# A change to a kernel

A Trainium2 kernel in Tile. Each change is traced through the code before it is run; then its result is given, and at the end why.

## The inputs

From the reference program:

~~~python
D_MODEL = 1024
BATCH = 1
SEQ = 1024
DEPTH = 1
MIX_WIDTH = D_MODEL
ATT_WIDTH = MIX_WIDTH // 2
GMLP_WIDTH = MIX_WIDTH - ATT_WIDTH
ATT_HEAD_DIM = 64
N_ATT_HEADS = ATT_WIDTH // ATT_HEAD_DIM
N_GMLP_GROUPS = 8
GMLP_GROUP_DIM = GMLP_WIDTH // N_GMLP_GROUPS
CHUNK = 128
Q_BLOCK = 128
D_FF = 2816
CONV_WIDTH = 3
EPS = 1e-6
Q_END = ATT_WIDTH
K_END = 2 * ATT_WIDTH
V_END = 3 * ATT_WIDTH
U_END = V_END + GMLP_WIDTH
G_END = U_END + GMLP_WIDTH
IN_COLS = G_END + N_ATT_HEADS
kernel_name = "fox_gmlp_convffn_hybrid"
_drawn_inputs = setup_inputs
def setup_inputs(seed: int = 0) -> dict:
    key = jax.random.key(seed)
    ks = jax.random.split(key, 16)
    f32 = jnp.float32
    x = jax.random.normal(ks[0], (BATCH, SEQ, D_MODEL), f32)
    norm_mix_g = 1.0 + 0.02 * jax.random.normal(ks[1], (DEPTH, D_MODEL), f32)
    w_in = jax.random.normal(ks[2], (DEPTH, D_MODEL, IN_COLS), f32) * D_MODEL ** -0.5
    b_forget = 2.0 + 0.5 * jax.random.normal(ks[3], (DEPTH, N_ATT_HEADS), f32)
    gmlp_norm_g = 1.0 + 0.02 * jax.random.normal(ks[4], (DEPTH, GMLP_WIDTH), f32)
    w_spatial = jax.random.normal(ks[5], (DEPTH, N_GMLP_GROUPS, CHUNK, CHUNK), f32) * CHUNK ** -0.5
    b_spatial = 1.0 + 0.1 * jax.random.normal(ks[6], (DEPTH, N_GMLP_GROUPS, CHUNK), f32)
    w_out = jax.random.normal(ks[7], (DEPTH, MIX_WIDTH, D_MODEL), f32) * MIX_WIDTH ** -0.5
    norm_ffn_g = 1.0 + 0.02 * jax.random.normal(ks[8], (DEPTH, D_MODEL), f32)
    w_up = jax.random.normal(ks[9], (DEPTH, D_MODEL, 2 * D_FF), f32) * D_MODEL ** -0.5
    conv_w = jax.random.normal(ks[10], (DEPTH, CONV_WIDTH, 2 * D_FF), f32) * CONV_WIDTH ** -0.5
    conv_b = 0.01 * jax.random.normal(ks[11], (DEPTH, 2 * D_FF), f32)
    w_down = jax.random.normal(ks[12], (DEPTH, D_FF, D_MODEL), f32) * D_FF ** -0.5
    norm_final_g = 1.0 + 0.02 * jax.random.normal(ks[13], (D_MODEL,), f32)
    return {"x": x, "norm_mix_g": norm_mix_g, "w_in": w_in, "b_forget": b_forget,
            "gmlp_norm_g": gmlp_norm_g, "w_spatial": w_spatial, "b_spatial": b_spatial,
            "w_out": w_out, "norm_ffn_g": norm_ffn_g, "w_up": w_up, "conv_w": conv_w,
            "conv_b": conv_b, "w_down": w_down, "norm_final_g": norm_final_g}
def setup_inputs(seed=0):
    import zlib
    import numpy as np
    out = dict(_drawn_inputs(seed))
    spreads = {}
    factors = {'norm_mix_g': 3.543,
     'gmlp_norm_g': 8.0,
     'norm_ffn_g': 4.552,
     'conv_b': 22.153,
     'norm_final_g': 7.537}
    for name, (base, spread) in spreads.items():
        noise = np.random.default_rng([zlib.crc32(name.encode()), seed]).standard_normal(out[name].shape)
        drawn = base * np.exp(spread * noise) if base else spread * noise
        out[name] = __import__('jax').numpy.asarray(drawn.astype(out[name].dtype))
    for name, factor in factors.items():
        out[name] = (out[name] * factor).astype(out[name].dtype)
    return out
~~~

## The kernel

This version passes the check below. Parts that the changes do not touch are left out, as marked.

~~~python
from contextlib import ExitStack
import concourse.bass as bass
import concourse.tile as tile
from concourse import mybir
from concourse.masks import make_identity
from concourse._compat import with_exitstack
F32 = mybir.dt.float32
F32R = mybir.dt.float32r
BF16 = mybir.dt.bfloat16
AF = mybir.ActivationFunctionType
ALU = mybir.AluOpType
AX = mybir.AxisListType
P = 128
EPS = 1e-6
BIG = 3.0e38
# ... lines 16 to 32 stand in the diff
    ps1 = ExitStack()
    psa = ps1.enter_context(tc.tile_pool(name="psa", bufs=4, space=bass.MemoryType.PSUM))
    uid = [0]
    def nm(s):
        uid[0] += 1
# ... lines 38 to 45 stand in the diff
        return psa.tile([P, 512], F32, tag=FTAG, bufs=FB, name=nm("pf"))
    def sbank():
        return psa.tile([P, 512], F32, tag="s", name=nm("ps"))
    def f32(ap):
        return ap.bitcast(F32)
# ... lines 51 to 58 stand in the diff
    lim = cst.tile([P, 1], F32, name="lim")
    dve.memset(eps, EPS)
    dve.memset(one, 1.0)
    dve.memset(lim, BIG)
    ident = cst.tile([P, P], F32, name="ident")
    make_identity(nc, ident)
    identb = cst.tile([P, P], BF16, name="identb")
    dve.tensor_copy(identb, ident)
    maskb = cst.tile([P, P], BF16, name="maskb")
# ... lines 68 to 75 stand in the diff
    ncq = cst.tile([P, 8, 8], F32, name="ncq")
    qd = drm.tile([8, 2, 64, 1024], F32, name="qd")
# ... lines 78 to 84 stand in the diff
        if len(XTAG[k]) == 1:
            t = sb(XTAG[k][0], [P, 2, 1024], F32R)
            return t[:, 0, :], t[:, 1, :]
        return tuple(sb(g, [P, 1024], F32R) for g in XTAG[k])
    X = [None] * 8
    def load_x(k):
        xr = sb("raw", [P, 1024])
        X[k] = xtile(k)
        parts = [(0, 512), (512, 1024)] if k == 0 else [(0, 1024)]
        for a, b in parts:
            sp.dma_start(out=xr[:, a:b], in_=xT[k * P:(k + 1) * P, a:b])
        for a, b in parts:
            act.activation(X[k][0][:, a:b], xr[:, a:b], AF.Copy, scale=g1[:, k:k + 1])
            dve.scalar_tensor_tensor(out=X[k][1][:, a:b], in0=xr[:, a:b], scalar=g1[:, k:k + 1],
                                     in1=f32(X[k][0][:, a:b]), op0=ALU.mult, op1=ALU.subtract)
    def split_w(src, hl, hi_eng="act", lo_eng="dve"):
        h, l = hl
        if hi_eng == "act":
            act.copy(h, src)
        elif hi_eng == "pool":
            pool.tensor_copy(h, src)
        else:
            dve.tensor_copy(h, src)
        eng = dve if lo_eng == "dve" else pool
        eng.tensor_tensor(out=l, in0=src, in1=f32(h), op=ALU.subtract)
    def tm_block(bi, first, evac):
        banks = ([bank() for _ in range(BB)] + ([fbank()] if FTAG == 'f' else [])
                 + [sbank() for _ in range(4)])
        for kk in range(4):
            if first:
                load_x(2 * kk)
            wr = sb("raw", [P, 2, 512])
            whl = sb("whl", [P, 2, 2, 512], F32R)
            if first and kk == 0:
                for j in range(2):
                    sp.dma_start(out=wr[:, j, :], in_=wtm[bi, kk, :, j, :])
                    split_w(wr[:, j, :], (whl[:, 0, j, :], whl[:, 1, j, :]))
            else:
                sp.dma_start(out=wr, in_=wtm[bi, kk])
                split_w(wr, (whl[:, 0], whl[:, 1]))
            if first:
                load_x(2 * kk + 1)
            for j in range(2):
                k = 2 * kk + j
                for tt in range(8):
                    xs = slice(tt * P, (tt + 1) * P)
                    pe.matmul(banks[tt], X[k][0][:, xs], whl[:, 0, j, :], start=(k == 0), stop=False)
                    pe.matmul(banks[tt], X[k][0][:, xs], whl[:, 1, j, :], start=False, stop=False)
                    pe.matmul(banks[tt], X[k][1][:, xs], whl[:, 0, j, :], start=False, stop=(k == 7))
        for tt in range(8):
            evac(tt, banks[tt])
    def rstd_pass():
        for c in range(4):
            xa = sb("A", [P, 2, 1024])
            sp.dma_start(out=xa, in_=xtok[2 * c * P:(2 * c + 2) * P, :].rearrange("(j p) d -> p j d", p=P))
            for j in range(2):
                tt = 2 * c + j
                act.activation(xa[:, j, :], xa[:, j, :], AF.Square, accum_out=ss1[:, tt:tt + 1])
        act.activation(rstd1, ss1, AF.Sqrt, bias=eps[:, 0:1], scale=1.0 / 1024)
        dve.reciprocal(rstd1, rstd1)
    vgt = []
    def evac_vg(tt, ps):
        if tt % 4 == 0:
            vgt.append(sb("G", [P, 4, 512]))
        act.activation(vgt[tt // 4][:, tt % 4, :], ps, AF.Gelu_apprx_tanh, scale=rstd1[:, tt:tt + 1])
    ut = []
    def evac_u(tt, ps):
        if tt % 4 == 0:
            ut.append(sb("A", [P, 4, 512]))
        act.activation(ut[tt // 4][:, tt % 4, :], ps, AF.Gelu_apprx_tanh, scale=rstd1[:, tt:tt + 1])
    V = []
    def evac_v(tt, ps):
        if tt % 2 == 0:
            V.append(sb("V", [P, 2, 8, 2, 64], F32R))
        v = V[tt // 2]
        p3 = ps.rearrange("p (h d) -> p h d", h=8)
        act.activation(v[:, tt % 2, :, 0, :], p3, AF.Copy, scale=rstd1[:, tt:tt + 1])
        dve.scalar_tensor_tensor(out=v[:, tt % 2, :, 1, :], in0=p3, scalar=rstd1[:, tt:tt + 1],
                                 in1=f32(v[:, tt % 2, :, 0, :]), op0=ALU.mult, op1=ALU.subtract)
    pend = []
    tm_block(0, True, lambda tt, ps: pend.append((tt, ps)))
    rstd_pass()
    for tt, ps in pend:
        evac_vg(tt, ps)
    vgs = [None] * 4
    def gate_norm():
        gms = cst.tile([P, 64], F32, name="gms")
        gg = sb("raw", [P, 512])
        sp.dma_start(out=gg, in_=ggain.to_broadcast((P, 512)))
        for hf in range(2):
            sq = sb("G", [P, 4, 512])
            pool.tensor_tensor(out=sq, in0=vgt[hf], in1=vgt[hf], op=ALU.mult)
            dve.tensor_reduce(out=gms[:, hf * 32:(hf + 1) * 32],
                              in_=sq.rearrange("p t (g d) -> p (t g) d", d=64), axis=AX.X, op=ALU.add)
        act.activation(gms, gms, AF.Sqrt, bias=eps[:, 0:1], scale=1.0 / 64)
        dve.reciprocal(gms, gms)
        for c in range(4):
            vgs[c] = sb("H", [P, 2, 2, 8, 64], F32R)
        for hf in range(2):
            v3 = vgt[hf].rearrange("p t (g d) -> p (t g) d", d=64)
            dve.tensor_tensor(out=v3, in0=v3,
                              in1=gms[:, hf * 32:(hf + 1) * 32].unsqueeze(2).to_broadcast((P, 32, 64)),
# ... lines 187 to 189 left out
            for c in range(4):
                src = vgt[hf][:, :, c * P:(c + 1) * P].rearrange("p t (g d) -> p g t d", g=2)
                h = vgs[c][:, 0, :, hf * 4:hf * 4 + 4, :]
                l = vgs[c][:, 1, :, hf * 4:hf * 4 + 4, :]
                act.copy(h, src)
                dve.tensor_tensor(out=l, in0=src, in1=f32(h), op=ALU.subtract)
    gate_norm()
    tm_block(1, False, evac_u)
    rb = sb("G", [P, 1024])
    pst = bank()
    pe.transpose(pst[0:8, 0:P], rstd1, ident)
    rbt = sb("raw", [8, P])
    dve.tensor_copy(rbt, pst[0:8, 0:P])
    sp.dma_start(out=rbd, in_=rbt)
    sp.dma_start(out=rb, in_=rbd.rearrange("a b -> (a b)").unsqueeze(0).to_broadcast((P, 1024)))
    tm_block(2, False, evac_v)
    def forget():
        wf_sb = sb("raw", [P, 8, 8])
        sp.dma_start(out=wf_sb, in_=wf)
        sp.dma_start(out=bf_sb, in_=bfv)
        wf_hl = sb("raw", [P, 8, 64], F32R)
        pool.memset(f32(wf_hl), 0.0)
        dve.tensor_copy(wf_hl[:, :, 0:8], wf_sb)
        dve.tensor_tensor(out=wf_hl[:, :, 32:40], in0=wf_sb, in1=f32(wf_hl[:, :, 0:8]), op=ALU.subtract)
        z = sb("raw", [8, 1024])
        e = sb("raw", [8, 1024])
        for hf in range(2):
            ts_ = slice(hf * 512, hf * 512 + 512)
            ps = bank()
            for k in range(8):
                for s in range(2):
                    pe.matmul(ps[0:64, :], wf_hl[:, k, :], X[k][s][:, ts_], start=(k == 0 and s == 0),
                              stop=(k == 7 and s == 1))
            act.copy(z[:, ts_], ps[32:40, :])
            dve.tensor_tensor(out=z[:, ts_], in0=ps[0:8, :], in1=z[:, ts_], op=ALU.add)
        dve.tensor_tensor(out=z, in0=z, in1=rb[0:8, :], op=ALU.mult)
        dve.tensor_scalar(out=z, in0=z, scalar1=bf_sb[:, 0:1], scalar2=None, op0=ALU.add)
        dve.scalar_tensor_tensor(out=e, in0=z, scalar=-1.0, in1=z, op0=ALU.mult, op1=ALU.max)
        act.activation(e, e, AF.Exp, scale=-1.0)
        act.activation(e, e, AF.Ln, bias=one[0:8, 0:1])
        dve.tensor_scalar(out=z, in0=z, scalar1=-1.0, scalar2=0.0, op0=ALU.mult, op1=ALU.max)
        dve.tensor_tensor(out=z, in0=z, in1=e, op=ALU.add)
        dve.tensor_tensor_scan(out=e, data0=z, data1=z, initial=0.0, op0=ALU.add, op1=ALU.bypass)
        sp.dma_start(out=ncd, in_=e)
        ps = bank()
        for tt in range(8):
            pe.transpose(ps[:, tt * 8:(tt + 1) * 8], e[:, tt * P:(tt + 1) * P], ident[0:8, 0:8])
        dve.tensor_copy(ncq, ps[:, 0:64])
    forget()
    sgT = [None] * 4
    def spatial():
        wr = sb("raw", [P, 8, P])
        sp.dma_start(out=wr, in_=wsp)
        pool.affine_select(out=wr, in_=wr, pattern=[[0, 8], [1, P]], compare_op=ALU.is_ge,
                           fill=0.0, base=0, channel_multiplier=-1)
        ws = sb("whl", [P, 2, 8, P], F32R)
        split_w(wr, (ws[:, 0], ws[:, 1]))
        for g in range(8):
            c, j = g // 2, g % 2
            ps = bank()
# ... lines 250 to 252 left out
            for hf in range(2):
                u3 = ut[hf][:, :, g * 64:(g + 1) * 64]
                dve.scalar_tensor_tensor(out=u3, in0=ps[:, hf * 256:(hf + 1) * 256].rearrange("p (t d) -> p t d", d=64),
                                         scalar=bs[:, g:g + 1], in1=u3, op0=ALU.add, op1=ALU.mult)
        for c in range(4):
            sgT[c] = sb("G", [P, 2, 1024], F32R)
            for hf in range(2):
                ps = bank()
                for t in range(4):
                    pe.transpose(ps[:, t * P:(t + 1) * P], ut[hf][:, t, c * P:(c + 1) * P], ident)
                o = slice(hf * 512, hf * 512 + 512)
                act.copy(sgT[c][:, 0, o], ps)
                dve.tensor_tensor(out=sgT[c][:, 1, o], in0=ps, in1=f32(sgT[c][:, 0, o]), op=ALU.subtract)
    def qk_proj(p):
        for w in range(2):
            wr = sb("raw", [P, 1024])
            sp.dma_start(out=wr, in_=wqk[2 * p + w])
            whl = sb("whl", [P, 2, 1024], F32R)
            split_w(wr, (whl[:, 0], whl[:, 1]))
            pss = [sbank(), sbank()]
            for k in range(8):
                ks = slice(k * P, (k + 1) * P)
                for wi, xi in ((0, 0), (0, 1), (1, 0)):
                    for hf in range(2):
                        o = slice(hf * 512, hf * 512 + 512)
                        pe.matmul(pss[hf], whl[:, wi, ks], X[k][xi][:, o], start=(k == 0 and wi == 0 and xi == 0),
                                  stop=(k == 7 and wi == 1))
            st = sb("H", [P, 2, 1024])
            for hf in range(2):
                o = slice(hf * 512, hf * 512 + 512)
                dve.scalar_tensor_tensor(out=st[:, 1, o], in0=pss[hf], scalar=(-0.125 if w == 0 else 1.0),
                                         in1=rb[:, o], op0=ALU.mult, op1=ALU.mult)
            act.copy(st[:, 0, :].bitcast(F32R), st[:, 1, :])
            pool.tensor_tensor(out=st[:, 1, :], in0=st[:, 1, :], in1=st[:, 0, :], op=ALU.subtract)
            dst = qd if w == 0 else kd
            for j in range(2):
                sp.dma_start(out=dst[2 * p + j].rearrange("s d t -> d s t"), in_=st[j * 64:(j + 1) * 64])
    qk_proj(0)
    spatial()
    for p in range(1, 4):
# ... lines 293 to 299 stand in the diff
        A, B = sb("x1", [P, 1024], F32R), sb("x1", [P, 1024], F32R)
        nck, B2 = sb("x2", [P, 1024]), sb("x2", [P, 1024], F32R)
        sp.dma_start(out=f32(A), in_=qd[h].rearrange("s d t -> (s d) t"))
        sp.dma_start(out=f32(B), in_=kd[h].rearrange("s d t -> (s d) t"))
        sp.dma_start(out=nck, in_=ncd[h:h + 1, :].to_broadcast((P, 1024)))
        sp.dma_start(out=f32(B2[0:64, :]), in_=kd[h, 1])
        sp.dma_start(out=f32(B2[64:128, :]), in_=kd[h, 0])
        if hh == 0:
            attF[p] = sb("H", [P, 2, 1024])
        rs = sml.tile([P, 8], F32, tag="rs", name=nm("rs"))
        po = None
        tlow = sb("H", [P, 10 * P])
        for i in order:
            w1, w2 = (2 * i + 1) * P, (2 * i + 2) * P
            tp = tlow[:, 3 * i * P:3 * i * P + w1 + w2] if i < 2 else sb(TTAG[i], [P, w1 + w2])
            tj = (tp[:, 0:w1], tp[:, w1:w1 + w2])
            for jj in range(2):
                j = 2 * i + jj
                n = (j + 1) * P
                qs = slice(j * P, (j + 1) * P)
                t = tj[jj]
                pool.tensor_scalar(out=t, in0=nck[:, 0:n], scalar1=-1.0, scalar2=ncq[:, j, h:h + 1],
                                   op0=ALU.mult, op1=ALU.add)
                mn = sml.tile([P, 2], F32, tag="mn", name=nm("mn"))
                lo_ = lim[:, 0:1]
                for c in range(0, n, 512):
                    e = min(n, c + 512)
                    last = e == n
                    ps = sbank()
                    pe.matmul(ps[:, 0:e - c], A[:, qs], B[:, c:e], start=True, stop=False)
                    pe.matmul(ps[:, 0:e - c], A[:, qs], B2[:, c:e], start=False, stop=not last)
                    if last:
                        pe.matmul(ps[:, e - c - P:e - c], identb, maskb, start=False, stop=True)
                    m = mn[:, c // 512:c // 512 + 1]
                    dve.tensor_tensor_reduce(out=t[:, c:e], in0=ps[:, 0:e - c], in1=t[:, c:e], scale=1.0,
                                             scalar=lo_, op0=ALU.add, op1=ALU.min, accum_out=m)
                    lo_ = m
                act.activation(t, t, AF.Exp, bias=lo_, scale=-1.0, accum_out=rs[:, j:j + 1])
            for _ in range(FILL[4 * h + list(order).index(i)]):
                next(filler, None)
            if i % 2 == 0:
                po = bank()
            oc = (i % 2) * 256
            for k0 in range(0, 2 * i + 2, 2):
                pt = sb("pt", [P, 2, 512], F32R)
                ptr = bank()
                diag = k0 == 2 * i
                blocks = [(k0, 0, 0), (k0, 1, 128)] + ([(k0 + 1, 1, 256)] if diag else
                                                      [(k0 + 1, 0, 256), (k0 + 1, 1, 384)])
                w = 384 if diag else 512
                for k, jj, c in blocks:
                    pe.transpose(ptr[:, c:c + P], tj[jj][:, k * P:(k + 1) * P], ident)
                act.copy(pt[:, 0, 0:w], ptr[:, 0:w])
                dve.tensor_tensor(out=pt[:, 1, 0:w], in0=ptr[:, 0:w], in1=f32(pt[:, 0, 0:w]), op=ALU.subtract)
                for k in (k0, k0 + 1):
                    lhs = V[k // 2][:, k % 2, h, :, :].rearrange("p s d -> p (s d)")
                    half = k == 2 * i + 1
                    o = (k - k0) * 256
                    n = 128 if half else 256
                    oo = oc + (128 if half else 0)
                    for s in range(2):
                        pe.matmul(po[:, oo:oo + n], lhs, pt[:, s, o:o + n], start=(k == 0 and s == 0),
                                  stop=(s == 1 and half))
            if i % 2 == 1:
                hf = i // 2
                o = slice(hf * 512, hf * 512 + 512)
                r = slice(hh * 64, hh * 64 + 64)
                act.copy(attF[p][r, 0, o], po[64:128, :])
                dve.tensor_tensor(out=attF[p][r, 0, o], in0=po[0:64, :], in1=attF[p][r, 0, o], op=ALU.add)
        ptr = bank()
        rt = sb("t01", [8, P])
        dve.reciprocal(rs, rs)
        pe.transpose(ptr[0:8, 0:P], rs, ident)
        act.copy(rt, ptr[0:8, 0:P])
        sp.dma_start(out=rsd[h], in_=rt)
        sp.dma_start(out=attF[p][hh * 64:hh * 64 + 64, 1, :],
                     in_=rsd[h].rearrange("a b -> (a b)").unsqueeze(0).to_broadcast((64, 1024)))
        if hh == 1:
            attT[p] = sb("A" if p < 2 else "G", [P, 2, 1024], F32R)
            f = attF[p]
            pool.tensor_tensor(out=f[:, 0, :], in0=f[:, 0, :], in1=f[:, 1, :], op=ALU.mult)
# ... lines 381 to 558 stand in the diff
    x = g["x"][0]
    w_in = g["w_in"][0]
    kp = w_in.reshape(8, P, 2568)
    tm = np.stack([kp[:, :, 2048:2560], kp[:, :, 1536:2048], kp[:, :, 1024:1536]])
    tm = tm.reshape(3, 4, 2, P, 512).transpose(0, 1, 3, 2, 4)
    qk = np.stack([kp[:, :, (b % 2) * 512 + (b // 2) * P:(b % 2) * 512 + (b // 2 + 1) * P] for b in range(8)])
    qk = qk.transpose(0, 2, 1, 3).reshape(8, P, 1024)
    wf = kp[:, :, 2560:2568].transpose(1, 0, 2)
# ... lines 567 to 590 stand in the diff
~~~

## The check

Each version is built for the chip and then run in the instruction-level simulator with its race detector on. The run must end, and the outputs must be finite and agree with the reference within bounds. A version can fail by a data race, a semaphore race, a deadlock, NaN or inf, wrong values, a read of memory that it has not written, or a refusal by the build. The simulator fills memory that was never written with NaN and refuses most reads of bytes that still belong to an earlier tile. Tile gives a tile its slot at its first write; tiles of one tag take their slots in the order in which the code first writes them, while other ready work may be reordered; a deadlock over slots is found when the kernel is built.

## Change 1, to the kernel above

~~~diff
--- before.py
+++ after.py
@@ -16,17 +16,18 @@
 NFF = 22
 FILLS = [1, 2] * 10 + [2] + [0] * 11
 FCFG = ("b", 4, 4)
-C_G1, C_G2, C_GF, C_BS, C_CW = 0, 8, 16, 24, 32
+C_G1, C_BS, C_CW = 0, 8, 16
 C_CB = C_CW + 44 * 3
 C_N = C_CB + 44
 @with_exitstack
 def block_kernel(ctx: ExitStack, tc: tile.TileContext, xT, xtok, wtm, wqk, wf, cpk, bfv,
-                 ggain, wsp, wout, wup, wdn, outT):
+                 ggain, g2r, gfr, wsp, woa, wos, wup, wdn, out):
     nc = tc.nc
     act, dve, pool, pe, sp = nc.scalar, nc.vector, nc.gpsimd, nc.tensor, nc.sync
     cst = ctx.enter_context(tc.tile_pool(name="cst", bufs=1))
     sml = ctx.enter_context(tc.tile_pool(name="sml", bufs=4))
-    big = ctx.enter_context(tc.tile_pool(name="big", bufs=1))
+    early = tc.alloc_tile_pool(name="early", bufs=1)
+    late = tc.alloc_tile_pool(name="late", bufs=1, side="right")
     drm = ctx.enter_context(tc.tile_pool(name="drm", bufs=1, space=bass.MemoryType.DRAM))
     FILL = FILLS
     FTAG, FB, BB = FCFG
@@ -38,8 +39,9 @@
         return f"{s}_{uid[0]}"
     BUFS = {"at": 3, "x1": 4, "x2": 4, "t3": 1, "t2": 1, "t01": 1, "pt": 3, "V": 4, "H": 4, "G": 4, "A": 2,
             "whl": 2, "raw": 3}
+    LATE = ("A", "G", "whl", "raw", "pt")
     def sb(tag, shape, dt=F32):
-        return big.tile(shape, dt, tag=tag, bufs=BUFS[tag], name=nm(tag))
+        return (late if tag in LATE else early).tile(shape, dt, tag=tag, bufs=BUFS[tag], name=nm(tag))
     def bank():
         return psa.tile([P, 512], F32, tag="b", bufs=BB, name=nm("pb"))
     def fbank():
@@ -51,8 +53,6 @@
     cp = cst.tile([P, C_N], F32, name="cp")
     sp.dma_start(out=cp, in_=cpk)
     g1 = cp[:, C_G1:C_G1 + 8]
-    g2 = cp[:, C_G2:C_G2 + 8]
-    gf = cp[:, C_GF:C_GF + 8]
     bs = cp[:, C_BS:C_BS + 8]
     eps = cst.tile([P, 1], F32, name="eps")
     one = cst.tile([P, 1], F32, name="one")
@@ -68,8 +68,6 @@
     pool.memset(maskb, 0.0)
     pool.affine_select(out=maskb, in_=maskb, pattern=[[-1, P]], compare_op=ALU.is_ge,
                        fill=BIG, base=0, channel_multiplier=1)
-    ones = cst.tile([P, P], F32R, name="ones")
-    pool.memset(f32(ones), 1.0)
     bf_sb = cst.tile([8, 1], F32, name="bf_sb")
     rstd1 = cst.tile([P, 8], F32, name="rstd1")
     ss1 = cst.tile([P, 8], F32, name="ss1")
@@ -78,7 +76,9 @@
     kd = drm.tile([8, 2, 64, 1024], F32, name="kd")
     rbd = drm.tile([8, P], F32, name="rbd")
     ncd = drm.tile([8, 1024], F32, name="ncd")
-    hpd = drm.tile([4, P, 2, 1024], F32, name="hpd")
+    hpd = drm.tile([8, P, 1024], F32, name="hpd")
+    h2d = drm.tile([8, P, 1024], F32, name="h2d")
+    hx = drm.tile([NFF // 2, 7, P, 512], F32, name="hx")
     rsd = drm.tile([8, 8, P], F32, name="rsd")
     XTAG = [("x1", "x1"), ("x1", "x1"), ("x2", "x2"), ("x2", "x2"), ("t3",), ("t2",), ("t01", "pt"), ("pt", "pt")]
     def xtile(k):
@@ -293,7 +293,6 @@
         qk_proj(p)
     attT = [None] * 4
     attF = [None] * 4
-    hT = [None] * 4
     TTAG = ["t01", "t01", "t2", "t3"]
     def att_head(h, order=(0, 1, 2, 3)):
         p, hh = h // 2, h % 2
@@ -381,178 +380,317 @@
             act.copy(attT[p][:, 0, :], f[:, 0, :])
             pool.tensor_tensor(out=attT[p][:, 1, :], in0=f[:, 0, :], in1=f32(attT[p][:, 0, :]), op=ALU.subtract)
     def sg_out():
-        for dp in range(4):
-            wr = sb("raw", [P, 2, 512])
-            sp.dma_start(out=wr, in_=wout[1, dp])
-            whl = sb("whl", [P, 2, 2, 512], F32R)
-            split_w(wr, (whl[:, 0], whl[:, 1]), "act", "pool")
-            for j in range(2):
-                D = 2 * dp + j
-                hs = sb("raw", [P, 1024])
-                sp.dma_start(out=hs, in_=xT[D * P:(D + 1) * P, :])
-                for hf in range(2):
-                    o = slice(hf * 512, hf * 512 + 512)
-                    ps = fbank()
-                    for k in range(4):
-                        ks = slice(k * P, (k + 1) * P)
-                        pe.matmul(ps, whl[:, 0, j, ks], sgT[k][:, 0, o], start=(k == 0), stop=False)
-                        pe.matmul(ps, whl[:, 0, j, ks], sgT[k][:, 1, o], start=False, stop=False)
-                        pe.matmul(ps, whl[:, 1, j, ks], sgT[k][:, 0, o], start=False, stop=(k == 3))
-                    dve.tensor_tensor(out=hs[:, o], in0=ps, in1=hs[:, o], op=ALU.add)
-                    if hf == 1:
-                        sp.dma_start(out=hpd[dp, :, j, :], in_=hs)
-                    yield
+        for hf in range(2):
+            o = slice(hf * 512, hf * 512 + 512)
+            whs = []
+            for kp in range(2):
+                wr = sb("raw", [P, 2, 512])
+                sp.dma_start(out=wr, in_=wos[hf, kp])
+                whl = sb("whl", [P, 2, 2, 512], F32R)
+                split_w(wr, (whl[:, 0], whl[:, 1]), "act", "pool")
+                whs.append(whl)
+            for tt in range(8):
+                ts_ = slice(tt * P, (tt + 1) * P)
+                hs = sb("raw", [P, 512])
+                sp.dma_start(out=hs, in_=xtok[ts_, o])
+                ps = fbank()
+                for k in range(4):
+                    w = whs[k // 2]
+                    pe.matmul(ps, sgT[k][:, 0, ts_], w[:, 0, k % 2, :], start=(k == 0), stop=False)
+                    pe.matmul(ps, sgT[k][:, 0, ts_], w[:, 1, k % 2, :], start=False, stop=False)
+                    pe.matmul(ps, sgT[k][:, 1, ts_], w[:, 0, k % 2, :], start=False, stop=(k == 3))
+                dve.tensor_tensor(out=hs, in0=ps, in1=hs, op=ALU.add)
+                sp.dma_start(out=hpd[tt, :, o], in_=hs)
+                yield
     filler = sg_out()
     for h in range(8):
         att_head(h)
-    xn = [None] * 8
+    for _ in filler:
+        pass
     wo = []
-    for dp in range(4):
-        wr = sb("raw", [P, 2, 512])
-        sp.dma_start(out=wr, in_=wout[0, dp])
-        whl = sb("whl" if dp < 2 else "V", [P, 2, 2, 512], F32R)
+    for k in range(4):
+        wr = sb("raw", [P, 1024])
+        sp.dma_start(out=wr, in_=woa[k])
+        whl = sb("whl" if k < 2 else "G", [P, 2, 1024], F32R)
         split_w(wr, (whl[:, 0], whl[:, 1]), "act", "pool")
         wo.append(whl)
-    for dp in range(4):
-        hT[dp] = sb("H", [P, 2, 1024])
-        sp.dma_start(out=hT[dp], in_=hpd[dp])
-    def row_rstd(acc, hl, rrow, n, ps):
-        act.copy(hl[0], acc)
-        dve.tensor_tensor(out=hl[1], in0=acc, in1=f32(hl[0]), op=ALU.subtract)
-        pe.matmul(ps[:, 0:n], ones, hl[0], start=True, stop=False)
-        pe.matmul(ps[:, 0:n], ones, hl[1], start=False, stop=True)
-        act.activation(rrow, ps[:, 0:n], AF.Sqrt, bias=eps[:, 0:1], scale=1.0 / 1024)
-        dve.reciprocal(rrow, rrow)
-    nt = sb("G", [P, 4, 512])
-    nt2 = sb("G", [P, 4, 512], F32R)
-    for hf in range(2):
-        o = slice(hf * 512, hf * 512 + 512)
-        acc = nt[:, hf, :]
-        for D in range(8):
-            dp, j = D // 2, D % 2
+    g2b = cst.tile([P, 1024], F32, name="g2b")
+    sp.dma_start(out=g2b, in_=g2r.to_broadcast((P, 1024)))
+    ss2 = cst.tile([P, 8], F32, name="ss2")
+    early.release()
+    upl = tc.alloc_tile_pool(name="upl", bufs=1, reuse_waits="tile")
+    xtp = tc.alloc_tile_pool(name="xtp", bufs=1, reuse_waits="tile")
+    XB = {}
+    for n in ("B11", "B21"):
+        XB[n] = upl.tile([P, 2, 4, 512], F32R, tag="x" + n, name="x" + n)
+    def ut_(pool_, tag, shape, dt, bufs):
+        return pool_.tile(shape, dt, tag=tag, bufs=bufs, name=nm(tag))
+    xt = {n: xtp.tile([P, 4, 512], F32, tag="xt" + n, name="xt" + n) for n in ("B11", "B21", "B12", "B22")}
+    h2 = [None] * 8
+    def wout(tt):
+        ts_ = slice(tt * P, (tt + 1) * P)
+        h2[tt] = sb("pt", [P, 1024])
+        sp.dma_start(out=h2[tt], in_=hpd[tt])
+        for hf in range(2):
+            o = slice(hf * 512, hf * 512 + 512)
             ps = bank()
             for k in range(4):
-                ks = slice(k * P, (k + 1) * P)
-                pe.matmul(ps, wo[dp][:, 0, j, ks], attT[k][:, 0, o], start=(k == 0), stop=False)
-                pe.matmul(ps, wo[dp][:, 0, j, ks], attT[k][:, 1, o], start=False, stop=False)
-                pe.matmul(ps, wo[dp][:, 1, j, ks], attT[k][:, 0, o], start=False, stop=(k == 3))
-            hv = hT[dp][:, j, o]
-            dve.tensor_tensor(out=hv, in0=ps, in1=hv, op=ALU.add)
-            if D == 0:
-                act.activation(acc, hv, AF.Square)
+                pe.matmul(ps, attT[k][:, 0, ts_], wo[k][:, 0, o], start=(k == 0), stop=False)
+                pe.matmul(ps, attT[k][:, 0, ts_], wo[k][:, 1, o], start=False, stop=False)
+                pe.matmul(ps, attT[k][:, 1, ts_], wo[k][:, 0, o], start=False, stop=(k == 3))
+            dve.tensor_tensor(out=h2[tt][:, o], in0=ps, in1=h2[tt][:, o], op=ALU.add)
+        sp.dma_start(out=h2d[tt], in_=h2[tt])
+        sq = sb("raw", [P, 1024])
+        act.activation(sq, h2[tt], AF.Square, accum_out=ss2[:, tt:tt + 1])
+        r = ss2[:, tt:tt + 1]
+        act.activation(r, r, AF.Sqrt, bias=eps[:, 0:1], scale=1.0 / 1024)
+        dve.reciprocal(r, r)
+        dve.scalar_tensor_tensor(out=h2[tt], in0=h2[tt], scalar=r, in1=g2b, op0=ALU.mult, op1=ALU.mult)
+    def flip(tt):
+        half = "1" if tt < 4 else "2"
+        c = (tt % 4) * P
+        for kh in range(2):
+            ps = sbank()
+            for j in range(4):
+                k = 4 * kh + j
+                pe.transpose(ps[:, j * P:(j + 1) * P], h2[tt][:, k * P:(k + 1) * P], ident)
+            dst = xt["B%d%s" % (kh + 1, half)][:, :, c:c + P]
+            p3 = ps.rearrange("p (k t) -> p k t", k=4)
+            if kh == 0:
+                act.copy(dst, p3)
             else:
-                act.activation(nt[:, 2, :], hv, AF.Square)
-                dve.tensor_tensor(out=acc, in0=acc, in1=nt[:, 2, :], op=ALU.add)
-        rrow = nt[:, hf, :]
-        row_rstd(acc, (nt2[:, 2 * hf, :], nt2[:, 2 * hf + 1, :]), rrow, 512, bank())
-        for D in range(8):
-            if hf == 0:
-                xn[D] = xtile(D)
-            hv = hT[D // 2][:, D % 2, o]
-            tmp = sb("raw", [P, 512])
-            dve.scalar_tensor_tensor(out=tmp, in0=hv, scalar=g2[:, D:D + 1], in1=rrow, op0=ALU.mult, op1=ALU.mult)
-            act.copy(xn[D][0][:, o], tmp)
-            eng = dve if D % 2 else pool
-            eng.tensor_tensor(out=xn[D][1][:, o], in0=tmp, in1=f32(xn[D][0][:, o]), op=ALU.subtract)
+                dve.tensor_copy(dst, p3)
+    def xsplit(n, src):
+        act.copy(XB[n][:, 0], src)
+        dve.tensor_tensor(out=XB[n][:, 1], in0=src, in1=f32(XB[n][:, 0]), op=ALU.subtract)
+    for tt in range(8):
+        wout(tt)
+        if tt >= 1:
+            flip(tt - 1)
+        if tt == 4:
+            xsplit("B11", xt["B11"])
+            xsplit("B21", xt["B21"])
+    flip(7)
     ps1.close()
-    psd = ctx.enter_context(tc.tile_pool(name="psd", bufs=2, space=bass.MemoryType.PSUM))
-    psb = ctx.enter_context(tc.tile_pool(name="psb", bufs=4, space=bass.MemoryType.PSUM))
-    def bank():
-        return psb.tile([P, 512], F32, tag="b", name=nm("pb"))
-    def dbl():
-        return psd.tile([P, 1024], F32, tag="d", name=nm("pd"))
-    acts = [None] * NFF
-    wds = [None] * NFF
-    def up(i):
-        ca = sb("A", [P, 2, 1024])
-        whls = []
-        for s in range(2):
-            wr = sb("raw", [P, 1024])
-            sp.dma_start(out=wr, in_=wup[i, s])
-            whl = sb("V", [P, 2, 1024], F32R)
-            split_w(wr, (whl[:, 0], whl[:, 1]), "act", "pool")
-            whls.append(whl)
-        pss = [dbl(), dbl()]
-        def mm(s, k, hf):
+    late.release()
+    upr = tc.alloc_tile_pool(name="upr", bufs=1, side="right", reuse_waits="tile")
+    for n in ("T2", "T3", "T1", "T4", "B22"):
+        XB[n] = upr.tile([P, 2, 4, 512], F32R, tag="x" + n, name="x" + n)
+    psu = tc.alloc_tile_pool(name="psu", bufs=2, space=bass.MemoryType.PSUM, reuse_waits="tile")
+    def combos():
+        b11, b12, b21, b22 = (xt[n] for n in ("B11", "B12", "B21", "B22"))
+        dve.tensor_tensor(out=b11, in0=b11, in1=b12, op=ALU.subtract)
+        xsplit("B22", b22)
+        dve.tensor_tensor(out=b12, in0=b22, in1=b12, op=ALU.subtract)
+        dve.tensor_tensor(out=b22, in0=b22, in1=b11, op=ALU.add)
+        xsplit("T2", b22)
+        xsplit("T3", b12)
+        xsplit("T1", b11)
+        pool.tensor_tensor(out=b21, in0=b22, in1=b21, op=ALU.subtract)
+        xsplit("T4", b21)
+    def product(ps, w, xb, first, last):
+        n = 0
+        for k in range(4):
             ks = slice(k * P, (k + 1) * P)
-            o = slice(hf * 512, hf * 512 + 512)
             for wi, xi in ((0, 0), (0, 1), (1, 0)):
-                pe.matmul(pss[s][:, o], whls[s][:, wi, ks], xn[k][xi][:, o], start=(k == 0 and wi == 0 and xi == 0),
-                          stop=(k == 7 and wi == 1))
-        def conv(s):
-            ps = pss[s]
-            ch = s * NFF + i
-            c = ca[:, s, :]
-            w = [cp[:, C_CW + ch * 3 + t:C_CW + ch * 3 + t + 1] for t in range(3)]
-            act.activation(c, ps, AF.Identity, bias=cp[:, C_CB + ch:C_CB + ch + 1], scale=w[2])
-            dve.scalar_tensor_tensor(out=c[:, 1:1024], in0=ps[:, 0:1023], scalar=w[1], in1=c[:, 1:1024],
-                                     op0=ALU.mult, op1=ALU.add)
-            dve.scalar_tensor_tensor(out=c[:, 2:1024], in0=ps[:, 0:1022], scalar=w[0], in1=c[:, 2:1024],
-                                     op0=ALU.mult, op1=ALU.add)
-        if i == 0:
-            for hf in range(2):
-                for s in range(2):
-                    for k in range(8):
-                        mm(s, k, hf)
-            conv(0)
-            conv(1)
+                pe.matmul(ps, w[:, wi, ks], xb[:, xi, k, :], start=(first and n == 0), stop=(n == 11),
+                          skip_group_check=True)
+                n += 1
+    def upw(i):
+        wr = ut_(upl, "wr", [P, 4, 512], F32, 2)
+        sp.dma_start(out=wr, in_=wup[i])
+        a21, a22, a11, a12 = (wr[:, j, :] for j in range(4))
+        s = [ut_(upl, "sg", [P, 512], F32, 5) for _ in range(4)]
+        pool.tensor_tensor(out=s[0], in0=a21, in1=a22, op=ALU.add)
+        pool.tensor_tensor(out=s[1], in0=s[0], in1=a11, op=ALU.add)
+        pool.tensor_tensor(out=s[2], in0=a21, in1=a11, op=ALU.add)
+        pool.tensor_tensor(out=s[3], in0=s[1], in1=a12, op=ALU.add)
+        out = {}
+        for n, src in (("A11", a11), ("S2", s[1]), ("A12", a12), ("S3", s[2]), ("S1", s[0]), ("A22", a22), ("S4", s[3])):
+            t = ut_(upl, "wh", [P, 2, 512], F32R, 9)
+            split_w(src, (t[:, 0], t[:, 1]))
+            out[n] = t
+        return out
+    def psq(tag):
+        return psu.tile([P, 512], F32, tag=tag, name=nm("q" + tag))
+    HID = [None] * NFF
+    def up_a(i, w):
+        qa = psq("a")
+        x1 = ut_(pst_[0], "u", [P, 512], F32, 5)
+        ha = ut_(pst_[0], "h", [P, 1024], F32, 2)
+        product(qa, w["A11"], XB["B11"], True, True)
+        act.copy(x1, qa)
+        return qa, x1, ha
+    def up_a2(i, w, st):
+        qa, x1, ha = st
+        product(qa, w["A12"], XB["B21"], False, True)
+        act.copy(ha[:, 0:512], qa)
+    def conv(h, c, ch):
+        w = [cp[:, C_CW + ch * 3 + t:C_CW + ch * 3 + t + 1] for t in range(3)]
+        act.activation(c, h, AF.Identity, bias=cp[:, C_CB + ch:C_CB + ch + 1], scale=w[2])
+        dve.scalar_tensor_tensor(out=c[:, 1:1024], in0=h[:, 0:1023], scalar=w[1], in1=c[:, 1:1024],
+                                 op0=ALU.mult, op1=ALU.add)
+        dve.scalar_tensor_tensor(out=c[:, 2:1024], in0=h[:, 0:1022], scalar=w[0], in1=c[:, 2:1024],
+                                 op0=ALU.mult, op1=ALU.add)
+    def up_b(i, w, st, early_a2):
+        qa, x1, ha = st
+        pp = pst_[0]
+        qb = psq("b")
+        product(qb, w["S2"], XB["T2"], True, True)
+        u2 = ut_(pp, "u", [P, 512], F32, 5)
+        dve.tensor_tensor(out=u2, in0=qb, in1=x1, op=ALU.subtract)
+        if not early_a2:
+            up_a2(i, w, st)
+        qc = psq("c")
+        product(qc, w["S3"], XB["T3"], True, True)
+        u3 = ut_(pp, "u", [P, 512], F32, 5)
+        dve.tensor_tensor(out=u3, in0=u2, in1=qc, op=ALU.subtract)
+        qd_ = psq("d")
+        product(qd_, w["S1"], XB["T1"], True, True)
+        hg = ut_(pp, "h", [P, 1024], F32, 2)
+        dve.tensor_tensor(out=hg[:, 512:1024], in0=u3, in1=qd_, op=ALU.subtract)
+        product(qc, w["A22"], XB["T4"], False, True)
+        dve.tensor_tensor(out=hg[:, 0:512], in0=u2, in1=qc, op=ALU.subtract)
+        cg = ut_(pp, "cg", [P, 1024], F32, 1)
+        conv(hg, cg, NFF + i)
+        act.activation(cg, cg, AF.Silu)
+        product(qd_, w["S4"], XB["B22"], False, True)
+        dve.tensor_tensor(out=ha[:, 512:1024], in0=qd_, in1=u2, op=ALU.subtract)
+        ca = ut_(pp, "ca", [P, 1024], F32, 3)
+        conv(ha, ca, i)
+        dve.tensor_tensor(out=ca, in0=ca, in1=cg, op=ALU.mult)
+        HID[i] = ca
+        p_ = i // 2
+        if i % 2 == 0:
+            sp.dma_start(out=hx[p_, 0], in_=ca[:, 0:512])
         else:
-            for s in range(2):
-                for k in range(8):
-                    for hf in range(2):
-                        mm(s, k, hf)
-                conv(s)
-        act.activation(ca[:, 1, :], ca[:, 1, :], AF.Silu)
-        dve.tensor_tensor(out=ca[:, 0, :], in0=ca[:, 0, :], in1=ca[:, 1, :], op=ALU.mult)
-        a = sb("G", [P, 2, 1024], F32R)
-        acts[i] = a
-        split_w(ca[:, 0, :], (a[:, 0, :], a[:, 1, :]))
-        wr = sb("raw", [P, 1024])
-        sp.dma_start(out=wr, in_=wdn[i * P:(i + 1) * P, :])
-        whl = sb("whl", [P, 2, 1024], F32R)
-        split_w(wr, (whl[:, 0], whl[:, 1]), "act", "pool")
-        wds[i] = whl
-    def down(i0, hfs=(0, 1), after=None):
-        ffs = (i0, i0 + 1)
-        order = [(D, hf) for D in range(8) for hf in hfs]
-        for D, hf in order:
-            o = slice(hf * 512, hf * 512 + 512)
-            ds_ = slice(D * P, (D + 1) * P)
-            ps = bank()
-            n = 0
-            for f in ffs:
-                for wi, xi in ((0, 0), (0, 1), (1, 0)):
-                    pe.matmul(ps, wds[f][:, wi, ds_], acts[f][:, xi, o], start=(n == 0), stop=(n == 5))
+            sp.dma_start(out=hx[p_, 1], in_=ca[:, 0:512])
+            sp.dma_start(out=hx[p_, 2], in_=ca[:, 512:1024])
+            e, o = HID[i - 1], ca
+            s = [ut_(pp, "hs", [P, 512], F32, 3) for _ in range(4)]
+            dve.tensor_tensor(out=s[0], in0=e[:, 512:1024], in1=o[:, 512:1024], op=ALU.add)
+            dve.tensor_tensor(out=s[1], in0=s[0], in1=e[:, 0:512], op=ALU.add)
+            dve.tensor_tensor(out=s[2], in0=e[:, 0:512], in1=e[:, 512:1024], op=ALU.add)
+            dve.tensor_tensor(out=s[3], in0=s[1], in1=o[:, 0:512], op=ALU.add)
+            for j in range(4):
+                sp.dma_start(out=hx[p_, 3 + j], in_=s[j])
+    W0 = upw(0)
+    combos()
+    xtp.release()
+    pst_ = [tc.alloc_tile_pool(name="pst", bufs=1, reuse_waits="tile")]
+    W1 = upw(1)
+    sts = []
+    for i, w in ((0, W0), (1, W1)):
+        st = up_a(i, w)
+        sts.append(st)
+        up_a2(i, w, st)
+    up_b(0, W0, sts[0], True)
+    up_b(1, W1, sts[1], True)
+    for i in range(2, NFF):
+        w = upw(i)
+        up_b(i, w, up_a(i, w), False)
+    upr.release()
+    pst_[0].release()
+    upl.release()
+    psu.release()
+    dn = ctx.enter_context(tc.tile_pool(name="dn", bufs=1, reuse_waits="tile"))
+    psd = ctx.enter_context(tc.tile_pool(name="psd", bufs=1, space=bass.MemoryType.PSUM, reuse_waits="tile"))
+    NP = NFF // 2
+    gfb = dn.tile([P, 1024], F32, name="gfb")
+    ssf = dn.tile([P, 8, 2], F32, name="ssf")
+    banks = [psd.tile([P, 512], F32, name="k%d" % j) for j in range(8)]
+    def dt_(tag, shape, dt, bufs):
+        return dn.tile(shape, dt, tag=tag, bufs=bufs, name=nm(tag))
+    wd = [dn.tile([P, 4, 512], F32, name="wd%d" % p_) for p_ in range(NP)]
+    y = [None] * 8
+    XI = {"A11": 0, "A12": 1, "A22": 2, "S1": 3, "S2": 4, "S3": 5, "S4": 6}
+    def wload(p_, b):
+        sp.dma_start(out=wd[p_][:, b, :], in_=wdn[(2 * p_ + b // 2) * P:(2 * p_ + b // 2 + 1) * P, (b % 2) * 512:(b % 2) * 512 + 512])
+    def dprod(xn_, wsrc, bk, first, wb=None):
+        for p_ in range(NP):
+            xr = dt_("xr", [P, 512], F32, 4)
+            sp.dma_start(out=xr, in_=hx[p_, XI[xn_]])
+            if wb is not None:
+                wload(p_, wb)
+            xh = dt_("xh", [P, 2, 512], F32R, 4)
+            split_w(xr, (xh[:, 0], xh[:, 1]))
+            src = wsrc(p_)
+            wh = dt_("wh", [P, 2, 512], F32R, 4)
+            split_w(src, (wh[:, 0], wh[:, 1]))
+            for m in range(4):
+                ms = slice(m * P, (m + 1) * P)
+                n = 0
+                for xi, wi in ((0, 0), (0, 1), (1, 0)):
+                    pe.matmul(banks[bk + m], xh[:, xi, ms], wh[:, wi, :], start=(first and p_ == 0 and n == 0),
+                              stop=(p_ == NP - 1 and n == 2), skip_group_check=True)
                     n += 1
-            hv = hT[D // 2][:, D % 2, o]
-            dve.tensor_tensor(out=hv, in0=ps, in1=hv, op=ALU.add)
-            if after is not None:
-                after(D, hf, hv)
-    up(0)
-    up(1)
-    for g in range(NFF // 2):
-        if g + 1 < NFF // 2:
-            up(2 * g + 2)
-        if g < NFF // 2 - 1:
-            down(2 * g)
-            up(2 * g + 3)
-    nt = sb("V", [P, 4, 512])
-    nt2 = sb("V", [P, 4, 512], F32R)
-    for hf in range(2):
-        o = slice(hf * 512, hf * 512 + 512)
-        acc = nt[:, hf, :]
-        def after(D, hf, hv):
-            if D == 0:
-                act.activation(acc, hv, AF.Square)
-            else:
-                act.activation(nt[:, 2, :], hv, AF.Square)
-                dve.tensor_tensor(out=acc, in0=acc, in1=nt[:, 2, :], op=ALU.add)
-        down(NFF - 2, (hf,), after)
-        row_rstd(acc, (nt2[:, 2 * hf, :], nt2[:, 2 * hf + 1, :]), acc, 512, bank())
-        for D in range(8):
-            hv = hT[D // 2][:, D % 2, o]
-            dve.scalar_tensor_tensor(out=hv, in0=hv, scalar=gf[:, D:D + 1], in1=acc, op0=ALU.mult, op1=ALU.mult)
-            sp.dma_start(out=outT[D * P:(D + 1) * P, o], in_=hv)
+    def blk(b):
+        return lambda p_: wd[p_][:, b, :]
+    def t1(p_):
+        d = wd[p_]
+        pool.tensor_tensor(out=d[:, 0, :], in0=d[:, 0, :], in1=d[:, 1, :], op=ALU.subtract)
+        return d[:, 0, :]
+    def t2(p_):
+        d = wd[p_]
+        pool.tensor_tensor(out=d[:, 0, :], in0=d[:, 3, :], in1=d[:, 0, :], op=ALU.add)
+        return d[:, 0, :]
+    def t3(p_):
+        d = wd[p_]
+        pool.tensor_tensor(out=d[:, 1, :], in0=d[:, 3, :], in1=d[:, 1, :], op=ALU.subtract)
+        return d[:, 1, :]
+    def t4(p_):
+        d = wd[p_]
+        pool.tensor_tensor(out=d[:, 2, :], in0=d[:, 0, :], in1=d[:, 2, :], op=ALU.subtract)
+        return d[:, 2, :]
+    lo, hi = slice(0, 512), slice(512, 1024)
+    dprod("A11", blk(0), 0, True, 0)
+    x1 = [dt_("x1", [P, 512], F32, 4) for _ in range(4)]
+    x3 = [dt_("x3", [P, 512], F32, 4) for _ in range(4)]
+    u2 = [dt_("u2", [P, 512], F32, 4) for _ in range(4)]
+    for m in range(4):
+        act.copy(x1[m], banks[m])
+    dprod("S4", blk(3), 4, True, 3)
+    sp.dma_start(out=gfb, in_=gfr.to_broadcast((P, 1024)))
+    for tt in range(8):
+        y[tt] = dn.tile([P, 1024], F32, name="y%d" % tt)
+        sp.dma_start(out=y[tt], in_=h2d[tt])
+    for m in range(4):
+        act.copy(x3[m], banks[4 + m])
+    dprod("A12", blk(2), 0, False, 2)
+    for m in range(4):
+        dve.tensor_tensor(out=y[m][:, lo], in0=banks[m], in1=y[m][:, lo], op=ALU.add)
+        act.activation(u2[m], y[m][:, lo], AF.Square, accum_out=ssf[:, m, 0:1])
+    for p_ in range(NP):
+        wload(p_, 1)
+    dprod("S1", t1, 4, False)
+    for m in range(4):
+        dve.tensor_tensor(out=x3[m], in0=x3[m], in1=banks[4 + m], op=ALU.subtract)
+        dve.tensor_tensor(out=y[m][:, hi], in0=banks[4 + m], in1=y[m][:, hi], op=ALU.add)
+        pool.tensor_tensor(out=y[4 + m][:, hi], in0=y[4 + m][:, hi], in1=x3[m], op=ALU.add)
+    dprod("S2", t2, 0, True)
+    def finish(tt, sq):
+        r = ssf[:, tt, 0:1]
+        dve.tensor_tensor(out=r, in0=r, in1=ssf[:, tt, 1:2], op=ALU.add)
+        act.activation(r, r, AF.Sqrt, bias=eps[:, 0:1], scale=1.0 / 1024)
+        dve.reciprocal(r, r)
+        dve.scalar_tensor_tensor(out=y[tt], in0=y[tt], scalar=r, in1=gfb, op0=ALU.mult, op1=ALU.mult)
+        sp.dma_start(out=out[tt * P:(tt + 1) * P, :], in_=y[tt])
+    for m in range(4):
+        dve.tensor_tensor(out=u2[m], in0=banks[m], in1=x1[m], op=ALU.subtract)
+        pool.tensor_tensor(out=y[m][:, hi], in0=y[m][:, hi], in1=u2[m], op=ALU.subtract)
+        act.activation(x1[m], y[m][:, hi], AF.Square, accum_out=ssf[:, m, 1:2])
+        finish(m, None)
+        pool.tensor_tensor(out=y[4 + m][:, lo], in0=y[4 + m][:, lo], in1=u2[m], op=ALU.add)
+    dprod("S3", t3, 4, True)
+    for m in range(4):
+        dve.tensor_tensor(out=u2[m], in0=u2[m], in1=banks[4 + m], op=ALU.subtract)
+        pool.tensor_tensor(out=y[4 + m][:, hi], in0=y[4 + m][:, hi], in1=u2[m], op=ALU.add)
+        act.activation(x3[m], y[4 + m][:, hi], AF.Square, accum_out=ssf[:, 4 + m, 1:2])
+    dprod("A22", t4, 4, False)
+    for m in range(4):
+        dve.tensor_tensor(out=y[4 + m][:, lo], in0=y[4 + m][:, lo], in1=banks[4 + m], op=ALU.subtract)
+        act.activation(x3[m], y[4 + m][:, lo], AF.Square, accum_out=ssf[:, 4 + m, 0:1])
+        finish(4 + m, None)
 def layouts(inp):
     import numpy as np
     g = {n: np.asarray(a) for n, a in inp.items()}
@@ -567,24 +705,26 @@
     cw = g["conv_w"][0].reshape(3, 44, P).transpose(2, 1, 0).reshape(P, 132)
     cb = g["conv_b"][0].reshape(44, P).T
     col = lambda v: v.reshape(8, P).T
-    cpk = np.concatenate([col(g["norm_mix_g"][0]), col(g["norm_ffn_g"][0]), col(g["norm_final_g"]),
-                          g["b_spatial"][0].T, cw, cb], axis=1)
-    wo = g["w_out"][0].reshape(2, 4, P, 4, 2, P).transpose(0, 3, 2, 4, 1, 5).reshape(2, 4, P, 2, 512)
-    wu = g["w_up"][0].reshape(8, P, 2, NFF, P).transpose(3, 2, 1, 0, 4).reshape(NFF, 2, P, 1024)
+    cpk = np.concatenate([col(g["norm_mix_g"][0]), g["b_spatial"][0].T, cw, cb], axis=1)
+    w_out = g["w_out"][0]
+    woa = w_out[:512].reshape(4, P, 1024)
+    wos = w_out[512:].reshape(2, 2, P, 2, 512).transpose(3, 0, 2, 1, 4)
+    wu = g["w_up"][0].reshape(2, 4, P, 2, NFF, P).transpose(4, 2, 3, 0, 1, 5)[:, :, ::-1].reshape(NFF, P, 4, 512)
     r = {"xT": x.T, "xtok": x, "wtm": tm, "wqk": qk, "wf": wf, "cpk": cpk,
          "bfv": g["b_forget"][0].reshape(8, 1), "ggain": g["gmlp_norm_g"][0].reshape(1, 512),
-         "wsp": g["w_spatial"][0].transpose(2, 0, 1), "wout": wo, "wup": wu, "wdn": g["w_down"][0]}
+         "g2r": g["norm_ffn_g"][0].reshape(1, 1024), "gfr": g["norm_final_g"].reshape(1, 1024),
+         "wsp": g["w_spatial"][0].transpose(2, 0, 1), "woa": woa, "wos": wos, "wup": wu, "wdn": g["w_down"][0]}
     return {n: np.ascontiguousarray(a) for n, a in r.items()}
 def kernel(**inputs):
     import numpy as np
     import concourse.bacc as bacc
     from concourse.bass_utils import run_bass_kernel_spmd
     arrays = layouts(inputs)
-    nc = bacc.Bacc("TRN2", target_bir_lowering=False, num_devices=1)
+    nc = bacc.Bacc("TRN2", target_bir_lowering=False, num_devices=1, dynamic_dma_scratch_size=1024)
     args = {n: nc.dram_tensor(n, a.shape, mybir.dt.from_np(a.dtype), kind="ExternalInput").ap()
             for n, a in arrays.items()}
-    args["outT"] = nc.dram_tensor("outT", (1024, 1024), F32, kind="ExternalOutput").ap()
+    args["out"] = nc.dram_tensor("out", (1024, 1024), F32, kind="ExternalOutput").ap()
     with tile.TileContext(nc) as tc:
         block_kernel(tc, **args)
     r = run_bass_kernel_spmd(nc, [arrays], core_ids=[0])
-    return np.ascontiguousarray(r.results[0]["outT"].T)[None]
+    return np.ascontiguousarray(r.results[0]["out"])[None]
~~~

### Trace

1. Hunks in order.
- Constants: `C_N` shrinks to 192 columns. Signature: `g2r`, `gfr`, `woa`, `wos`, `out`. Pool `big` becomes `early` (left) and `late` (right: A, G, whl, raw, pt).
- `g2`, `gf`, `ones` go. `hpd` is reshaped; `h2d` and `hx` are new.
- `sg_out` makes token-major tiles from `wos`.
- Tail: `wo`, `g2b`, `ss2`; pools `upl`, `xtp`, `upr`, `psu`, `pst`; a seven-product up-projection per `i` (tags wr, sg, wh, u, h, cg, ca, hs; banks a, b, c, d).
- Down-projection: pools `dn`, `psd`, eight banks, seven `dprod` passes.
- `layouts`: `woa`, `wos`, `wup`; scratch set to 1024; output no longer transposed.

2. Does the attention phase still fit? Early: x1 16, x2 16, t3 8, t2 8, t01 4, V 32, H 32 = 116 KiB. Late: A 16, G 32, whl 16, raw 12, pt 12 = 88 KiB. Together 208896 bytes. `cst` is 768+512+256+256, six 32-byte tiles, 256+256, 4096 and 32 = 6624; `sml` is 256. The sum is 215776, against roughly 229376-1024, so about 228,200, if the scratch argument counts bytes per partition. It fits.

3. Space in the later phases. `upl`: 32 (two x tiles) + 16 (wr) + 10 (sg) + 36 (wh) = 94 KiB, or 96256 bytes. `xtp` is 32768. With late 90112 and 6880 the sum is 226016, about 2,200 bytes below the limit. Then `upr` 81920 + `upl` 96256 + `pst` (u 10, h 8, cg 4, ca 12, hs 6 = 40 KiB, 40960) + 6880 = 226016 as well. `dn` is about 188 KiB. PSUM: `psu` has four tags times two = 8 banks; `psd` has 8. All fit.

4. `sg_out`: `wos[hf, kp]` is [P, 2, 512] with k = 2kp+j, matching `whs[k // 2]` and `k % 2`. It holds two whl tiles per half, and whl has 2 slots; half 1 waits for the matmuls of half 0. There are 16 yields, as before. FILLS passes 16 at entry 10 (h=2), long before `attT[2]` asks for a G slot at h=5. That order holds.

5. Tail to `flip`: G takes sgT 0-3, attT 2-3, wo 2-3, the last four after the sgT readers are done. h2 keeps two tiles live in pt's 3 slots. `flip(3)` runs in trip tt=4 before `xsplit("B11", ...)`, so both source tiles are fully written.

6. Is the algebra right? With `b11 = b11 - b12` as T1, T3 = b22-b12, T2 = b22+T1, T4 = T2-b21, and S2 = a21+a22+a11, u2 = S2·T2 - A11·B11. The top-right block is S1·T1 + S4·B22 - u2; the bottom-left is u2 - (S3·T3 + A22·T4); the bottom-right is u2 - S3·T3 - S1·T1. Expanding, these are the four block products. `wup` with `[:, :, ::-1]` gives a21, a22, a11, a12 in the order `upw` unpacks. The down passes use the same signs, and `XI` matches the indices stored to `hx`. Values are right if the program runs.

7. Accumulating products: `product(qc, w["A22"], XB["T4"], False, True)` uses `start=False` in a bank whose bits the first product set, so it adds. PSUM permits a synchronised read in between, as the Trainium skill states for partial sums. The read of `qc` or `qd_` must therefore precede the second product in that bank; this ordering matters below.

8. Tag wh, 9 slots: W0 takes seven and W1's A11 and S2 take the rest. W1's A12 needs a W0 tile released; `up_a(0)` finishes with W0's A11, using only PSUM and `u`/`h` slots. W1's later tiles wait on further W0 products. Whether this is a cycle depends on `up_b(0)` being able to run.

9. Tag hs, 3 slots, four tiles: s[3] needs one released. s[0] is read by s[1] and by its DMA, neither of which needs s[3]. The DMA stands later in the code, but it is independent work on another queue, so no cycle arises here.

10. Tag h: `ha = ut_(pst_[0], "h", [P, 1024], F32, 2)` and `hg = ut_(pp, "h", [P, 1024], F32, 2)` share 2 slots. A middle trip, i=5: `up_a` makes `ha`, and `up_a2` inside `up_b` writes it first; `hg` takes the second slot. Trip 6 gets slots as trip 5's tiles end. That is sufficient.

11. First trips: the loop `for i, w in ((0, W0), (1, W1))` calls `up_a` and also `up_a2(i, w, st)` for both. `act.copy(ha[:, 0:512], qa)` is the first write of ha0 (slot 0), then of ha1 (slot 1). Next `up_b(0, W0, sts[0], True)` reaches `dve.tensor_tensor(out=hg[:, 512:1024], in0=u3, in1=qd_, ...)`, the first write of hg0, the third h tile. Which of the two can be released first?

12. ha0's last readers are the instructions of `conv(ha, ca, i)` in `up_b(0)`. They read `ha[:, 512:1024]`, which is written from `qd_` after `product(qd_, w["S4"], XB["B22"], False, True)`. That product overwrites the bank hg0's write must read first (step 7). So hg0 waits for ha0's slot, ha0 for the S4 product, and the S4 product for hg0.

13. Could ha1 end first? Its last readers are in `up_b(1)`, behind hg1, the fourth tile of the tag, which is first written after hg0. Could hg0 get a slot before ha1? Tiles of one tag are first written in code order, and `up_a2(1)` precedes `up_b(0)`. Reordering other work frees nothing. The cycle holds on every schedule.

14. Remaining: the `u` tag holds x1 twice, u2 and u3 of trip 0, then trip 1's, within 5 slots; x1 of trip 0 ends at u2. In `dn`, the x1, x3 and u2 lists hold four tiles in four slots. wd, y and bank tiles pass a name without a tag; the printed lines do not show how the builder tags them, so nothing is concluded.

15. Weighing: space fits, narrowly; algebra and layouts agree. The certain fault is three `h` tiles needed at once in 2 slots, during the two primed trips. Slots are assigned at the build, so the forecast is that the build reports a deadlock before any value is computed.

Verdict before the run: it deadlocks (chance of passing: 4 in 100).

### Result

The version deadlocked.

~~~text
DeadlockException: Deadlock detected!
Tile h_717_4298 (needed by I-4299, InstTensorTensor from kernel.py::551) is waiting for a slot of tag 'h' of pool 'pst' (bufs=2); all of that tag's slots are held by h_708_4199, h_711_4228.
Tile wr_805_4871 (needed by I-4872, InstDMACopy from kernel.py::501) is waiting for a slot of tag 'wr' of pool 'upl' (bufs=2); all of that tag's slots are held by wr_755_4574, wr_782_4729.
Tile u_748_4492 (needed by I-4493, InstTensorTensor from kernel.py::541) is waiting for a slot of tag 'u' of pool 'pst' (bufs=5); all of that tag's slots are held by u_713_4268, u_715_4283, u_721_4350, u_723_4365, u_745_4464.
Tile qc_749_4507 (needed by I-4508, InstMatmult from kernel.py::496) is waiting for a slot of tag 'c' of pool 'psu' (bufs=2); all of that tag's slots are held by qc_714_4270, qc_722_4352.
Tile qd_751_4522 (needed by I-4523, InstMatmult from kernel.py::496) is waiting for a slot of tag 'd' of pool 'psu' (bufs=2); all of that tag's slots are held by qd_716_4285, qd_724_4367.
Tile wh_765_4599 (needed by I-4600, InstTensorCopy from kernel.py::103) is waiting for a slot of tag 'wh' of pool 'upl' (bufs=9); all of that tag's slots are held by wh_693_4145, wh_705_4194, wh_740_4451, wh_741_4454, wh_742_4457, wh_743_4460, wh_762_4590, wh_763_4593, wh_764_4596.
If the tiles on a line above must be live at the same time, raise bufs= for their tag or give some of them another tag.
  line 727, in kernel: with tile.TileContext(nc) as tc:
~~~

## Trying a fix

Steps 11 to 13 found this fault: `h_708` and `h_711` are the primed `ha` tiles, and `h_717` is the first `hg`. A third `h` slot needs 4096 bytes where about 2,200 are free, so `ca`, which needs only a pair live, gives up one slot.

~~~diff
--- before.py
+++ after.py
@@ -518,5 +518,5 @@
         qa = psq("a")
         x1 = ut_(pst_[0], "u", [P, 512], F32, 5)
-        ha = ut_(pst_[0], "h", [P, 1024], F32, 2)
+        ha = ut_(pst_[0], "h", [P, 1024], F32, 3)
         product(qa, w["A11"], XB["B11"], True, True)
         act.copy(x1, qa)
@@ -548,5 +548,5 @@
         qd_ = psq("d")
         product(qd_, w["S1"], XB["T1"], True, True)
-        hg = ut_(pp, "h", [P, 1024], F32, 2)
+        hg = ut_(pp, "h", [P, 1024], F32, 3)
         dve.tensor_tensor(out=hg[:, 512:1024], in0=u3, in1=qd_, op=ALU.subtract)
         product(qc, w["A22"], XB["T4"], False, True)
@@ -557,5 +557,5 @@
         product(qd_, w["S4"], XB["B22"], False, True)
         dve.tensor_tensor(out=ha[:, 512:1024], in0=qd_, in1=u2, op=ALU.subtract)
-        ca = ut_(pp, "ca", [P, 1024], F32, 3)
+        ca = ut_(pp, "ca", [P, 1024], F32, 2)
         conv(ha, ca, i)
         dve.tensor_tensor(out=ca, in0=ca, in1=cg, op=ALU.mult)
~~~

Three slots hold `ha0`, `ha1` and `hg0`; `conv(hg, ...)` then frees one for `hg1`. Pool `pst` stays at 40960 bytes. With two `ca` slots, the next even trip waits for the previous pair's sums and DMAs, which need no later `ca`. The other waits in the message clear behind `hg0`. Untried values, races and the down phase, which the deadlock hid, are the remaining risk. Chance of passing: 85 in 100.

The patched version passed the check.

The run confirms that a third `h` slot, paid for with one of `ca`, clears the deadlock and that outputs are accepted; the patched version was not run on a chip. The patch cures the fault and keeps the change. It gives up an overlap: the first write of an even trip's `ca` now waits for the stores and sums that read the even tile two trips back. The limit of about 228,200 bytes behind "about 2,200 are free" still rests on step 2's assumption about the scratch argument.

## Why change 1 failed

The deciding rule is that a tile holds its slot from its first write until its last access, and that tiles of one tag are first written in code order. It comes from the way Tile assigns slots when the kernel is built. Before the change `up(i)` took a single `A` tile per trip, with both halves inside it, and no part of a later trip stood in front of its last use.

On a chip. The build stops while the instructions are being ordered, so no program exists and nothing reaches a chip.

The trace in hindsight. Steps 11 to 13 decided it, and they hold: the two holders and the waiter are those of the message, and the path through `qd_`, which the message does not print, follows from the printed code. Recounted: 6624 bytes in `cst`, 226016 in each tight phase, 188 KiB and the 64 bytes of `ssf` in `dn`, and 16 yields reached at entry 10. Step 2's limit rested on a guess about the scratch argument; the patched version moves 4096 bytes from `ca` to `h` inside `pst`, so its total is the same, and its pass shows only that the limit is at least 226016 bytes. Step 14's doubt about tiles without a tag is settled for this check, since those lines pass unchanged. The algebra of step 6 is also in the patched version, with values accepted. No second fault showed.

To carry over. When a loop body is primed for trips ahead, count the tiles of each tag written first by the primed calls plus the next one the body needs, and check whether any holder can finish without that next tile. When a slot is added near the space limit, add up each phase again in bytes.
